# A change to a kernel

A Trainium2 kernel in Tile. Each change is traced through the code before it is run; then its result is given, and at the end why.

## The inputs

From the reference program:

~~~python
D_MODEL = 1024
BATCH = 1
SEQ = 512
DEPTH = 1
DEC_BATCH = 8
DEC_SEQ = 4
PAST_LEN = 256
PAGE_SIZE = 128
D_CONV = 512
CONV_WIDTH = 3
N_HEADS = 8
HEAD_DIM = 64
D_ATTN = N_HEADS * HEAD_DIM
Q_BLOCK = 128
N_GROUPS = 4
EXPERTS_PER_GROUP = 4
N_EXPERTS = N_GROUPS * EXPERTS_PER_GROUP
TOP_K = 2
D_EXPERT = 512
LN_EPS = 1e-5
DEEPNORM_ALPHA = (2 * DEPTH) ** 0.25
DEEPNORM_BETA = (8 * DEPTH) ** -0.25
N_IN = 3 * D_CONV + 3 * D_ATTN + N_HEADS + 2 * D_MODEL
SPLIT_POINTS = (D_CONV, 2 * D_CONV, 3 * D_CONV,
                3 * D_CONV + D_ATTN, 3 * D_CONV + 2 * D_ATTN, 3 * D_CONV + 3 * D_ATTN,
                3 * D_CONV + 3 * D_ATTN + N_HEADS, 3 * D_CONV + 3 * D_ATTN + N_HEADS + D_MODEL)
kernel_name = 'hybrid_conv_fox_hmoe_decode_step'
_drawn_inputs = setup_inputs
def setup_inputs(seed: int = 0) -> dict:
    key = jax.random.key(seed)
    ks = jax.random.split(key, 24)
    n_pages = PAST_LEN // PAGE_SIZE
    n_used = DEC_BATCH * n_pages
    n_pool = n_used + (n_used + 3) // 4
    f32 = jnp.float32
    nrm = lambda k, shape, s: jax.random.normal(k, shape, f32) * s
    page_table = jax.random.permutation(ks[0], n_pool)[:n_used].reshape(DEC_BATCH, n_pages).astype(jnp.int32)
    return {
        'x_prompt': nrm(ks[1], (BATCH, SEQ, D_MODEL), 1.0),
        'x_sample': nrm(ks[2], (DEC_BATCH, DEC_SEQ, D_MODEL), 1.0),
        'cache_k': nrm(ks[3], (DEPTH, n_pool, PAGE_SIZE, N_HEADS, HEAD_DIM), 1.0),
        'cache_v': nrm(ks[4], (DEPTH, n_pool, PAGE_SIZE, N_HEADS, HEAD_DIM), 1.0),
        'cache_logf': jax.nn.log_sigmoid(3.0 + nrm(ks[5], (DEPTH, n_pool, PAGE_SIZE, N_HEADS), 1.0)),
        'state_conv': nrm(ks[6], (DEPTH, DEC_BATCH, CONV_WIDTH - 1, D_CONV), 0.5),
        'page_table': page_table,
        'w_in': nrm(ks[7], (DEPTH, D_MODEL, N_IN), D_MODEL ** -0.5),
        'b_f': 3.0 + nrm(ks[8], (DEPTH, N_HEADS), 0.5),
        'conv_w': nrm(ks[9], (DEPTH, CONV_WIDTH, D_CONV), 0.5),
        'w_conv_out': nrm(ks[10], (DEPTH, D_CONV, D_MODEL), D_CONV ** -0.5),
        'w_attn_out': nrm(ks[11], (DEPTH, D_ATTN, D_MODEL), D_ATTN ** -0.5),
        'w_o': nrm(ks[12], (DEPTH, D_MODEL, D_MODEL), DEEPNORM_BETA * D_MODEL ** -0.5),
        'ln1_g': 1.0 + nrm(ks[13], (DEPTH, D_MODEL), 0.05),
        'ln1_b': nrm(ks[14], (DEPTH, D_MODEL), 0.02),
        'w_group': nrm(ks[15], (DEPTH, D_MODEL, N_GROUPS), D_MODEL ** -0.5),
        'w_router': nrm(ks[16], (DEPTH, D_MODEL, N_EXPERTS), D_MODEL ** -0.5),
        'w1': nrm(ks[17], (DEPTH, N_EXPERTS, D_MODEL, D_EXPERT), D_MODEL ** -0.5),
        'w3': nrm(ks[18], (DEPTH, N_EXPERTS, D_MODEL, D_EXPERT), D_MODEL ** -0.5),
        'w2': nrm(ks[19], (DEPTH, N_EXPERTS, D_EXPERT, D_MODEL), DEEPNORM_BETA * D_EXPERT ** -0.5),
        'ln2_g': 1.0 + nrm(ks[20], (DEPTH, D_MODEL), 0.05),
        'ln2_b': nrm(ks[21], (DEPTH, D_MODEL), 0.02),
    }
def setup_inputs(seed=0):
    import zlib
    import numpy as np
    out = dict(_drawn_inputs(seed))
    spreads = {}
    factors = {'cache_logf': 4.753, 'ln2_b': 2.755}
    for name, (base, spread) in spreads.items():
        noise = np.random.default_rng([zlib.crc32(name.encode()), seed]).standard_normal(out[name].shape)
        drawn = base * np.exp(spread * noise) if base else spread * noise
        out[name] = __import__('jax').numpy.asarray(drawn.astype(out[name].dtype))
    for name, factor in factors.items():
        out[name] = (out[name] * factor).astype(out[name].dtype)
    return out
~~~

## The kernel

This version passes the check below. Parts that the changes do not touch are left out, as marked.

~~~python
from contextlib import ExitStack
import concourse.bass as bass
import concourse.tile as tile
from concourse import mybir
from concourse._compat import with_exitstack
from concourse.masks import make_identity
import concourse._compat as _compat
def _quiet(msg, *args, **kwargs):
    kwargs.pop("level", None)
_compat.warn_once_per_call_stack = _quiet
_compat.log.warn_once_per_call_stack = _quiet
F32 = mybir.dt.float32
F32R = mybir.dt.float32r
BF = mybir.dt.bfloat16
F16 = mybir.dt.float16
I32 = mybir.dt.int32
AF = mybir.ActivationFunctionType
ALU = mybir.AluOpType
AX = mybir.AxisListType.X
PSUM = bass.MemoryType.PSUM
D = 1024
NPR = 512
NSM = 32
T = NPR + NSM
HT = T // 2
NT = 5
NH = 8
HD = 64
PG = 128
NE = 16
NG = 4
EG = 4
NR = NG + NE
DE = 512
EPS = 1e-5
ALPHA = 2.0 ** 0.25
CAP = 96
BIG = 1.0e30
FAR = 1024.0
NRB = 2
NPRE = 6
UN0 = 2
SB = 3
NE0 = 2
TAIL = """add01 mean0- square0- add11 mean1- square1- add20 add21 mean2- square2- inverse0- factor0p norm_pool0-
# ... lines 46 to 48 left out
WB = 4
KC = 2
ORDER = (4, 0, 1, 2, 3)
RING = ["pre"] * NPRE + ["rawb"] * NRB + ["raw"] * 2 + ["half"] * 6
LAG = 2
MID = 4
FIRST = (1, 2, 3, 0, 4)
WARM = 8
HOLDO = 1
WS = 1
XF = 3
QK0 = 5
QK1 = 4
WX = 1
WU = 1
XW = 3
CW = 3
X1Q = "gggaa"
ACQ = "gggaa"
AQ0 = 3
PE0 = 2
P0 = 1000
PM = 2
ZPE = (3, 4)
AHEAD = 5
THR0 = 16
YB = 2
NXG = 3
VW = 260
LATE = (15, 16, 17)
ACTU = (13, 14)
C_XC, C_BG, C_CG, C_Q, C_K, C_V, C_FG, C_GA, C_GB = 0, 512, 1024, 1536, 2048, 2560, 3072, 3080, 4104
@with_exitstack
def layer_kernel(ctx: ExitStack, tc: tile.TileContext, i_, o_):
# ... lines 83 to 88 left out
    cf_rows = i_["cache_logf"].rearrange("l n p h -> (l n) (p h)")
    n_rows = ck_rows.shape[0]
    n_pool = cf_rows.shape[0]
    st_rows = i_["state_conv"].rearrange("l n r c -> (l n r) c")
    ptab = i_["page_table"]
# ... lines 94 to 112 left out
    def rows_of(t):
        return 128 if t < 4 else NSM
    x1d = tc.dram_tile([T, D], F32, name="x1d")
    acc = tc.dram_tile([T, D], F32, name="acc")
    cdr = tc.dram_tile([NH, NPR], F32, name="cdr")
    const = ctx.enter_context(tc.tile_pool(name="const", bufs=1))
    base_p = ctx.enter_context(tc.tile_pool(name="basep", bufs=1))
    psum = ctx.enter_context(tc.tile_pool(name="psum", bufs=1, space=PSUM))
    ph1 = ExitStack()
    p1 = ph1.enter_context(tc.tile_pool(name="p1", bufs=1))
    pha = ExitStack()
    pa = pha.enter_context(tc.tile_pool(name="pa", bufs=1, side="right"))
    def half(name, shape, dt=F32):
        return base_p.tile(shape, dt, name=name, tag="half", bufs=6)
    def halves_of(name, shape, dt=F32):
        return [half(f"{name}{a}", shape, dt) for a in range(2)]
    def ps_mm(name):
        return psum.tile([128, 2, 512], F32, name=name, tag="mm", bufs=2)
    def ps_s(name):
        return psum.tile([128, 512], F32, name=name, tag="s", bufs=2)
    def ps_t(name):
        return psum.tile([128, 4, 128], F32, name=name, tag="t", bufs=1)
    def ps_o(name):
        return psum.tile([128, 4, 128], F32, name=name, tag="o", bufs=1)
    def split(src, shape, name, eng=None):
        h = base_p.tile(shape, F32R, name=name + "h", tag="wh", bufs=WB)
        l = base_p.tile(shape, F32R, name=name + "l", tag="wl", bufs=WB)
        nc.scalar.activation(h, src, AF.Copy)
        (eng or nc.vector).tensor_sub(l, src, h.bitcast(F32))
        return h, l
    def mm3(out, ah, al, bh, bl, first, last):
        mm(out, al, bh, start=first, stop=False)
        mm(out, ah, bl, start=False, stop=False)
        return mm(out, ah, bh, start=False, stop=last)
    onesb = const.tile([128, 128], BF, name="onesb")
    nc.vector.memset(onesb, 1.0)
    wake = ps_s("wake")
    for a in range(WARM):
        mm(wake, onesb, onesb.unsqueeze(1).to_broadcast([128, 4, 128]), start=True, stop=True)
    ident = const.tile([128, 128], F32, name="ident")
    make_identity(nc, ident)
    def f8(name, dt=F32, shape=None):
        return p1.tile(shape or [128, 4, T], dt, name=name, tag="f8", bufs=5)
    def raw_tile(name, w=256):
        return base_p.tile([128, 8, w], F32, name=name, tag="raw", bufs=2)
    def raw_in(c0, name, w=256):
        r = raw_tile(name, w)
        raw_ins.append(nc.sync.dma_start(r, w_in[:, :, c0:c0 + w]))
        return r
    raw_ins = []
    xa = [f8(f"xa{a}", shape=[128, 2, D]) for a in range(3)]
    def x_in(t):
        n = rows_of(t)
        nc.sync.dma_start(xa[t // 2][:n, t % 2], x_p[t * 128:(t + 1) * 128, :] if t < 4 else x_s)
    x_in(0)
    rv = [raw_tile("wv0", VW)]
    for a in range(2):
        nc.sync.dma_start(rv[0][:, 4 * a:4 * a + 4], w_in[:, 4 * a:4 * a + 4, C_V:C_V + VW])
    x_in(1)
    x_in(2)
    x_in(3)
    x_in(4)
    rv.append(raw_in(C_V + VW, "wv1", VW))
    bfb = pa.tile([128, NH], F32, name="bfb")
    nc.gpsimd.dma_start(bfb, i_["b_f"].to_broadcast([128, NH]))
    cw = p1.tile([128, 3, 4], F32, name="cw")
    nc.gpsimd.dma_start(cw, i_["conv_w"].rearrange("l j (f p) -> p (l j) f", p=128),
                        allow_slow_non_contiguous=True)
    st_sb = p1.tile([16, 512], F32, name="st_sb", tag="stsb")
    nc.gpsimd.dma_start(st_sb, st_rows)
    ptb = pa.tile([128, 16], I32, name="ptb")
    nc.gpsimd.dma_start(ptb, ptab.rearrange("n j -> (n j)").unsqueeze(0).to_broadcast([128, 16]))
    pt16 = pa.tile([16, 1], I32, name="pt16")
    for j in range(2):
        nc.gpsimd.dma_start(pt16[8 * j:8 * j + 8, :], ptab[:, j:j + 1])
    wrr = const.tile([128, 8, NR], F32, name="wrr")
    nc.gpsimd.dma_start(wrr[:, :, :NG], w_g)
    nc.gpsimd.dma_start(wrr[:, :, NG:], w_r)
    gb = const.tile([128, 2, 8], F32, name="gb")
# ... lines 192 to 196 left out
    def x_feat(t):
        n = rows_of(t)
        cs = slice(t * 128, t * 128 + n)
        pm = [ps_t("xT"), ps_o("xT")]
        for k in range(8):
            nc.tensor.transpose(pm[k // 4][:, k % 4, :n], xa[t // 2][:n, t % 2, k * 128:(k + 1) * 128], ident[:n, :n])
        done = [nc.scalar.activation(xth[a][:, :, cs], pm[a][:, :, :n], AF.Copy) for a in range(2)]
        done += [nc.vector.tensor_sub(xtl[a][:, :, cs], pm[a][:, :, :n], xth[a][:, :, cs].bitcast(F32))
                 for a in range(2)]
        if t == NT - 1:
            for a in range(2):
                nc.vector.tensor_copy(smp[:, 4 * a:4 * a + 4], pm[a][:, :, :n])
        return done
    smp = pa.tile([128, 8, NSM], F32, name="smp")
    sel = const.tile([128, NSM], F32, name="sel")
    halves = [(0, slice(0, HT)), (1, slice(HT, T))]
    def sample_rows(name, smp, w_of, n, part):
        pm = ps_mm(name)
        for i in range(2):
            for c in range(4):
                k = 2 * c + i
                mm(pm[32 * c:32 * c + 32, 0, :n], smp[:, k], w_of(k), start=i == 0, stop=i == 1,
                   skip_group_check=True)
        nc.scalar.activation(part[:, :n], pm[:, 0, :n], AF.Copy)
        mm(pm[:NSM, 1, :n], sel, part[:, :n], start=True, stop=True)
        return pm[:NSM, 1, :n]
    v = pa.tile([128, NT, 512], F32, name="v")
    zf = pa.tile([128, NT, NH], F32, name="zf")
    nc.gpsimd.memset(zf[:, 4], 0.0)
    xs = [x_feat(0)]
    x0 = xs[0]
    nc.vector.tensor_reduce(sel, ident.rearrange("p (c j) -> p j c", c=4), axis=AX, op=ALU.add)
    for un in range(2):
        hl = []
        for a in (0, 3, 6):
            with ExitStack() as st:
                if un or a:
                    for i in x0[1::2]:
                        st.enter_context(tc.issue_after(i.ins))
                hl.append(split(rv[un][:, a:min(a + 3, 8)], [128, min(3, 8 - a), VW], "wv"))
        def w_of(k):
            return hl[k // 3][0][:, k % 3], hl[k // 3][1][:, k % 3]
        for t in (range(NT) if un == 0 else (4, 0, 1, 2, 3)):
            n = rows_of(t)
            if un == 0 and t + 1 < NT and t:
                xs.append(x_feat(t + 1))
                x0 = xs[min(t + 1, XW)]
            if t < 4:
                pm = ps_mm("pv")
                ts = slice(t * 128, t * 128 + n)
                for k in range(8):
                    if (un, t, k) == (0, 0, XF):
                        xs.append(x_feat(1))
                        x0 = xs[min(1, XW)]
                    mm3(pm[:n, 0, :VW], xth[k // 4][:, k % 4, ts], xtl[k // 4][:, k % 4, ts], *w_of(k), k == 0, k == 7)
                pv = pm[:n, 0, :VW]
            else:
                part = pa.tile([128, VW], F32, name="vpart", tag="at_t", bufs=2)
                pv = sample_rows("pvs", smp, lambda k: rv[un][:, k], VW, part)
            if un == 0:
                nc.scalar.activation(v[:n, t, :VW], pv, AF.Copy)
            else:
                nc.scalar.activation(v[:n, t, VW:], pv[:, :512 - VW], AF.Copy)
                nc.vector.tensor_add(zf[:n, t], pv[:, 512 - VW:], bfb[:n])
    nc.gpsimd.dma_start(vp_o.rearrange("(t p) c -> p t c", p=128), v[:, :4])
    nc.gpsimd.dma_start(vs_o, v[:NSM, 4])
    zz = zf.rearrange("p t h -> p (t h)")
    lft = pa.tile([128, NT, NH], F32, name="lft")
    def fs(name):
        return pa.tile([128, NT * NH], F32, name=name)
    az, ez, u, lu = fs("az"), fs("ez"), fs("uz"), fs("lu")
    nc.scalar.activation(az, zz, AF.Abs)
    nc.scalar.activation(ez, az, AF.Exp, scale=-1.0)
    nc.vector.tensor_scalar(u, ez, 1.0, None, op0=ALU.add)
    ln_done = nc.scalar.activation(lu, u, AF.Ln)
    wtab = const.tile([128, 1], F32, name="wtab")
    if WX:
        with tc.issue_after(ln_done.ins):
            nc.scalar.activation(wtab, az[:, 0:1], AF.Exp, scale=0.0)
    nc.vector.tensor_scalar(lu, lu, 1e-30, None, op0=ALU.add)
    nc.vector.tensor_scalar(u, u, 1.0, 1e-30, op0=ALU.subtract, op1=ALU.add)
    nc.vector.reciprocal(u, u)
    nc.vector.tensor_mul(lu, lu, u)
    nc.vector.tensor_mul(lu, lu, ez)
    nc.vector.scalar_tensor_tensor(lft.rearrange("p t h -> p (t h)"), zz, 0.0, lu, op0=ALU.min, op1=ALU.subtract)
    nc.gpsimd.dma_start(fp_o.rearrange("(t p) h -> p t h", p=128), lft[:, :4])
    nc.gpsimd.dma_start(fs_o, lft[:NSM, 4])
    held = ExitStack()
    held.enter_context(tc.issue_after(xs[CW][-1].ins))
    identb = const.tile([128, 128], BF, name="identb")
    nc.vector.tensor_copy(identb, ident)
    ones = pa.tile([128, 288], F32, name="ones")
    nc.gpsimd.memset(ones, 1.0)
    upto = pa.tile([128, 128], F32, name="upto")
    nc.gpsimd.affine_select(upto, ones[:, :128], pattern=[[1, 128]], compare_op=ALU.is_ge, fill=0.0,
                            base=0, channel_multiplier=-1)
    upto4 = pa.tile([NSM, NSM], F32, name="upto4")
    nc.gpsimd.affine_select(upto4.rearrange("p (n q) -> p n q", q=4),
                            upto[:NSM, :NSM].rearrange("p (n q) -> p n q", q=4), pattern=[[-4, 8], [0, 4]],
                            compare_op=ALU.is_ge, fill=0.0, base=0, channel_multiplier=1)
    cmask = pa.tile([128, 128], BF, name="cmask")
# ... lines 298 to 300 left out
    later = pa.tile([128, 128], F32, name="later")
    nc.gpsimd.affine_select(later, ones[:, :128], pattern=[[-1, 128]], compare_op=ALU.is_gt, fill=0.0,
                            base=0, channel_multiplier=1)
    before = const.tile([128, 128], BF, name="before")
    nc.gpsimd.affine_select(before, ones[:, :128], pattern=[[1, 128]], compare_op=ALU.is_gt, fill=0.0,
                            base=0, channel_multiplier=-1)
    rsel = pa.tile([NH, 4, NH, 4], F32, name="rsel")
# ... lines 308 to 310 left out
    prow = const.tile([128, 1], I32, name="prow")
    nc.gpsimd.iota(prow, pattern=[[0, 1]], base=0, channel_multiplier=1)
    pcol = const.tile([128, 1], F32, name="pcol")
    nc.vector.tensor_copy(pcol, prow)
    slot = const.tile([128, CAP], BF, name="slot")
    nc.gpsimd.iota(slot, pattern=[[1, CAP]], base=1, channel_multiplier=0,
                   allow_small_or_imprecise_dtypes=True)
    rn = pa.tile([128, 2], F32, name="rn")
    rni = pa.tile([128, 2], I32, name="rni")
# ... lines 320 to 322 left out
    coln = p1.tile([128, 2, 8, 4], F32, name="coln", tag="trc", bufs=2)
# ... lines 324 to 327 left out
    smask = pa.tile([128, 2, 32], BF, name="smask")
    for g in range(2):
        a = p1.tile([128, 32], F32, name="sma", tag="tra", bufs=2)
        b = p1.tile([128, 32], F32, name="smb", tag="trb", bufs=2)
        nc.vector.tensor_scalar(a, coln[:, 0].rearrange("p a b -> p (a b)"), -4.0 * g, rn[:, 0:1],
                                op0=ALU.add, op1=ALU.is_equal)
        nc.vector.tensor_scalar(b, coln[:, 1].rearrange("p a b -> p (a b)"), rn[:, 1:2], None,
                                op0=ALU.is_le)
        nc.vector.tensor_mul(a, a, b)
        nc.vector.tensor_scalar(smask[:, g], a, 1.0, BIG, op0=ALU.subtract, op1=ALU.mult)
    pgi = pa.tile([128, 16], I32, name="pgi")
# ... lines 339 to 341 left out
    def page(rows, x, slot_):
        nc.gpsimd.indirect_dma_start(out=pages[slot_ // 4][:, slot_ % 4], out_offset=None, in_=rows,
                                     in_offset=bass.IndirectOffsetOnAxis(ap=pgi[:, x:x + 1], axis=0))
    for x in range(8):
        page(ck_rows, x, x)
    def proj_steps(wh, wl, box, name="pj"):
        pm = ps_mm(name)
        for hf, cs in halves:
            for k in range(8):
                mm3(pm[:, hf, :HT], wh[:, k], wl[:, k], xth[k // 4][:, k % 4, cs], xtl[k // 4][:, k % 4, cs], k == 0, k == 7)
                if k == 3:
                    yield
            if hf == 0:
                yield
        box.append(pm[:, :, :HT])
    def proj(wh, wl):
        box = []
        for _ in proj_steps(wh, wl, box):
            pass
        return box[0]
    def h2(ap):
        return ap.rearrange("p (a b) -> p a b", a=2)
    def cols(raw, c, name):
        return split(raw[:, :, c * 128:(c + 1) * 128], [128, 8, 128], name)
    qT, kT = f8("qT"), f8("kT")
    def qk_steps(un):
        raws = [raw_in(c0 + 256 * un, "wqk") for c0 in (C_Q, C_K)]
        for c in range(2):
            for dst, raw, sc in ((qT, raws[0], HD ** -0.5), (kT, raws[1], 1.0)):
                box = []
                yield from proj_steps(*cols(raw, c, "wqk"), box)
                nc.scalar.activation(h2(dst[:, 2 * un + c]), box[0], AF.Copy, scale=sc)
                yield
    stT = p1.tile([128, 4, 16], F32, name="stT")
    ych, ycl = f8("ych", F32R), f8("ycl", F32R)
    ctl = p1.tile([128, 4, 2 + 16], F32, name="ctl")
    def conv_steps():
        for un in range(2):
            rc = raw_in(C_CG + 256 * un, "wcg")
            rx = raw_in(C_XC + 256 * un, "wxc")
            rb = None
            vs = []
            for c in range(2):
                f = 2 * un + c
                box = []
                yield from proj_steps(*cols(rc, c, "wcg"), box)
                cg = p1.tile([128, T], F32, name="cg", tag="tra", bufs=2)
                nc.scalar.activation(h2(cg), box[0], AF.Copy)
                yield
                box = []
                yield from proj_steps(*cols(rx, c, "wxc"), box)
                pm = box[0]
                U = p1.tile([128, 2 + NPR + 48], F32, name="U", tag="trb", bufs=2)
# ... lines 395 to 401 left out
                V = p1.tile([128, T], F32, name="V", tag="trc", bufs=2)
                Vs = V[:, NPR:].rearrange("p (n q) -> p n q", q=4)
                nc.vector.tensor_scalar(V[:, :NPR], U[:, 0:NPR], cw[:, 0, f:f + 1], None, op0=ALU.mult)
                nc.vector.tensor_scalar(Vs, Us[:, :, 0:4], cw[:, 0, f:f + 1], None, op0=ALU.mult)
                for j in (1, 2):
                    nc.vector.scalar_tensor_tensor(V[:, :NPR], U[:, j:j + NPR], cw[:, j, f:f + 1], V[:, :NPR],
# ... lines 408 to 411 left out
                nc.vector.tensor_copy(ctl[:, f, 2:].rearrange("p (n r) -> p n r", r=2), Us[:, :, 4:6])
                vs.append(V)
                yield
            rb = raw_in(C_BG + 256 * un, "wbg")
            for c in range(2):
                f = 2 * un + c
                box = []
                yield from proj_steps(*cols(rb, c, "wbg"), box)
                V = vs[c]
                nc.vector.tensor_mul(h2(V), h2(V), box[0])
                nc.scalar.activation(ych[:, f], V, AF.Copy)
                nc.vector.tensor_sub(ycl[:, f], V, ych[:, f].bitcast(F32))
                yield
    def run(gen, n=10 ** 9):
        for _ in range(n):
            if next(gen, run) is run:
                return
# ... lines 429 to 437 left out
    cq = pa.tile([128, 4, NH], F32, name="cq")
    nc.vector.tensor_copy(cq.rearrange("p t h -> p (t h)"), cpv[:, :32])
    esb = pa.tile([NH, NSM], F32, name="esb")
# ... lines 441 to 444 left out
    nege = pa.tile([NH, NSM], F32, name="nege")
    nc.vector.tensor_scalar(nege, esb, -1.0, None, op0=ALU.mult)
    run(first_qk, QK1)
    sps = ps_o("sps")
    for f in range(4):
        nc.tensor.transpose(sps[:, f, :16], st_sb[:, f * 128:(f + 1) * 128], ident[:16, :16])
    nc.vector.tensor_copy(stT, sps[:, :, :16])
    cqT = ps_t("cqT")
    for t in range(4):
        nc.tensor.transpose(cqT[:NH, t], cq[:, t], ident)
    cc = p1.tile([NH, NPR], F32, name="cc", tag="stsb")
    nc.vector.tensor_copy(cc, cqT[:NH].rearrange("p a b -> p (a b)"))
    nc.gpsimd.dma_start(cdr, cc)
    run(first_qk)
    def later_steps():
        yield from qk_steps(1)
        yield from conv_steps()
    rest = later_steps()
    OT = f8("OT")
    ckbs = {}
    qks = {}
    def scores(pr, i):
        if i == 0:
            ckbs[pr] = pa.tile([128, 2, NPR], F32, name="ckb", tag="ckb", bufs=2)
            for hh in range(2):
                nc.gpsimd.dma_start(ckbs[pr][:, hh], cdr[2 * pr + hh:2 * pr + hh + 1, :].to_broadcast([128, NPR]))
        if i == 1:
            h_ = base_p.tile([128, 2, NPR], F32R, name="qkh", tag="wh", bufs=WB)
            l_ = base_p.tile([128, 2, NPR], F32R, name="qkl", tag="wl", bufs=WB)
            for a, src in enumerate((qT, kT)):
                nc.scalar.activation(h_[:, a], src[:, pr, :NPR], AF.Copy)
                nc.vector.tensor_sub(l_[:, a], src[:, pr, :NPR], h_[:, a].bitcast(F32))
            qks[pr] = (h_, l_)
        n = 128 * (i + 1)
        nm = pa.tile([128, 3, 2], F32, name="nm", tag="nm", bufs=4)
        out = []
        for hh in range(2):
            rs = slice(64 * hh, 64 * hh + 64)
            S = ps_s("S")
            if i == 0:
                mm(S[:, :n], qT[rs, pr, :n], kT[rs, pr, :n], start=True, stop=False, skip_group_check=True)
            else:
                h_, l_ = qks[pr]
                a, b = (slice(i * 128, n), slice(0, n))
# ... lines 489 to 493 left out
            tt = pa.tile([128, 512], F32, name="at_t", tag="at_t", bufs=2)
            nc.vector.scalar_tensor_tensor(tt[:, :n], S[:, :n], cq[:, i, h:h + 1], ckbs[pr][:, hh, :n],
                                           op0=ALU.add, op1=ALU.subtract)
            nc.vector.tensor_reduce(nm[:, 0, hh:hh + 1], tt[:, :n], axis=AX, op=ALU.max, negate=True)
            pp = pa.tile([128, 512], F32, name="at_p", tag="at_p", bufs=4)
            nc.scalar.activation(pp[:, :n], tt[:, :n], AF.Exp, bias=nm[:, 0, hh:hh + 1],
                                 accum_out=nm[:, 1, hh:hh + 1])
            out.append(pp)
        nc.vector.reciprocal(nm[:, 2], nm[:, 1])
        for hh in range(2):
            nc.vector.tensor_scalar(out[hh][:, :n], out[hh][:, :n], nm[:, 2, hh:hh + 1], None, op0=ALU.mult)
        return out
    def weights_t(i, pp):
        ptp = ps_mm("ptp")
        for hh in range(2):
            for j in range(i + 1):
                nc.tensor.transpose(ptp[:, hh, j * 128:(j + 1) * 128], pp[hh][:, j * 128:(j + 1) * 128], ident)
        pt = pa.tile([128, 2, 512], F32, name="at_pt", tag="at_pt", bufs=2)
        n = 128 * (i + 1)
        nc.scalar.activation(pt[:, :, :n], ptp[:, :, :n], AF.Copy)
        return pt
    def values(pr, i, pt):
        po = (ps_t if i % 2 else ps_o)("po")[:, 0]
        for j in range(i + 1):
            for hh in range(2):
                h = 2 * pr + hh
                mm(po[64 * hh:64 * hh + 64], v[:, j, h * HD:(h + 1) * HD], pt[:, hh, j * 128:(j + 1) * 128],
                   start=j == 0, stop=j == i, skip_group_check=True)
        nc.scalar.activation(OT[:, pr, i * 128:(i + 1) * 128], po, AF.Copy)
    jobs = [(pr, i) for pr in range(4) for i in range(4)]
    pp = scores(*jobs[0])
    for x, (pr, i) in enumerate(jobs):
        if x == 13:
            lg = pa.tile([16, PG, NH], F32, name="lg", tag="ckb", bufs=2)
            nc.gpsimd.indirect_dma_start(out=lg.rearrange("p a b -> p (a b)"), out_offset=None, in_=cf_rows,
                                         in_offset=bass.IndirectOffsetOnAxis(ap=pt16[:, 0:1], axis=0))
        run(rest, 1)
        nxt = scores(*jobs[x + 1]) if x + 1 < len(jobs) else None
        pt = weights_t(i, pp)
        run(rest, 1)
# ... lines 534 to 537 left out
    for h in range(NH):
        nc.tensor.transpose(lpv[:, h], lg[:, :, h], ident[:16, :16])
    lt = pa.tile([128, 16, NH], F32, name="lt", tag="lt")
    nc.vector.tensor_copy(lt.rearrange("p x h -> p h x"), lpv)
# ... lines 542 to 547 left out
    dd = pa.tile([128, 2, 64], F32, name="dd", tag="dd")
    nc.vector.tensor_copy(dd, dps[:, 0].rearrange("p (a b) -> p a b", a=2))
    for g in range(2):
        tg = NPR + 16 * g
        qbd = pa.tile([128, 4, 4, 32], F32, name="qbd", tag="at_t", bufs=2)
# ... lines 553 to 559 left out
        eqr = pa.tile([NH, 4, NH, 4], F32, name="eqr", tag="eqr")
# ... lines 561 to 564 left out
        dde = pa.tile([128, 2, 32, 4], F32, name="dde", tag="dde")
# ... lines 566 to 568 left out
        S = ps_s("Ss")
# ... lines 570 to 574 left out
        for j in range(2):
            mm(S[:, j * 128:(j + 1) * 128], dde[:, j].rearrange("p a b -> p (a b)"), ident, start=j == 0, stop=False,
               skip_group_check=True)
        for x in range(8):
            n, j = x // 2, x % 2
            kps = (ps_t if x % 2 else ps_o)("kps")
            for pr in range(4):
                nc.tensor.transpose(kps[:, pr], pages[x // 4][:, x % 4, pr * 128:(pr + 1) * 128], ident)
            page(cv_rows, 8 * g + x, x)
            kt = pa.tile([128, 4, 128], F32, name="kt", tag="at_pt", bufs=2)
            nc.scalar.activation(kt, kps, AF.Copy)
            run(rest, 1)
            for pr in range(4):
# ... lines 588 to 590 left out
        nm = pa.tile([128, 3], F32, name="nms", tag="nm", bufs=4)
        nc.vector.tensor_reduce(nm[:, 0:1], S[:, :288], axis=AX, op=ALU.max, negate=True)
        pp = pa.tile([128, 288], F32, name="sp", tag="at_t", bufs=2)
        nc.scalar.activation(pp, S[:, :288], AF.Exp, bias=nm[:, 0:1], accum_out=nm[:, 1:2])
        nc.vector.reciprocal(nm[:, 2:3], nm[:, 1:2])
        if WS and g == 1:
            nc.scalar.activation(wtab, nm[:, 1:2], AF.Sigmoid, scale=0.0)
        run(rest, 2)
        ptp = ps_t("sptp")
        for j in range(2):
            nc.tensor.transpose(ptp[:, j], pp[:, j * 128:(j + 1) * 128], ident)
        nc.tensor.transpose(ptp[:NSM, 2], pp[:, 256:288], ident)
        pt = pa.tile([128, 3, 128], F32, name="spt", tag="at_pt", bufs=2)
        nc.vector.tensor_copy(pt[:, :2], ptp[:, :2])
# ... lines 605 to 615 left out
        so = pa.tile([128, 512], F32, name="so", tag="at_p", bufs=4)
        nc.vector.tensor_scalar(so, po, nm[:, 2:3], None, op0=ALU.mult)
        run(rest, 1)
        sot = ps_t("sot")
        for pr in range(4):
            nc.tensor.transpose(sot[:, pr], so[:, pr * 128:(pr + 1) * 128], ident)
        sov = sot.rearrange("p a (n h q) -> p a n h q", n=4, h=NH)
        ov = OT[:, :, tg:tg + 16].rearrange("p a (n q) -> p a n q", q=4)
# ... lines 624 to 629 left out
    for t in range(NT):
# ... lines 631 to 634 left out
        ko = pa.tile([128, 4, 128], F32, name="ko", tag="at_pt", bufs=2)
# ... lines 636 to 643 left out
    cpo = p1.tile([2, 512], F32, name="cpo", tag="tra", bufs=2)
# ... lines 645 to 649 left out
    cso = p1.tile([16, 512], F32, name="cso", tag="tra", bufs=2)
    cso_last = nc.vector.tensor_copy(cso, cps[:16].rearrange("p a b -> p (a b)"))
    nc.gpsimd.dma_start(cs_o, cso)
    def raw_4k(src, name, tag="raw"):
        r = base_p.tile([128, 4, 512], F32, name=name, tag=tag, bufs=2)
        nc.sync.dma_start(r, src)
        return r
    pha.close()
    pr_p = ctx.enter_context(tc.tile_pool(name="prp", bufs=1, side="right"))
    loads = []
    ring = {"n": 0, "p": 0, "e": []}
    ring_order = RING
    def raw_e(src, name):
        if ring["e"]:
            return ring["e"].pop(0)
        return raw_load(src, name)
    def raw_load(src, name):
# ... lines 667 to 670 left out
        elif kind == "pre":
            r = pr_p.tile([128, 4, 512], F32, name=name, tag="pre", bufs=NPRE)
        elif kind == "raw":
            r = base_p.tile([128, 4, 512], F32, name=name, tag="raw", bufs=2)
        else:
            r = p2.tile([128, 4, 512], F32, name=name, tag="rawb", bufs=NRB)
# ... lines 677 to 688 left out
        if ring["n"] > THR0:
            tc.add_manual_dep(ld.ins, loads[-1 - AHEAD].ins.name,
# ... lines 691 to 695 left out
    def branch(w_out, c_gate, sh, sl, first):
        late = []
        def output(f, e, wh, wl, c):
            m = mix[f // 4][:, f % 4]
            py = ps_mm("py")
            for hf, cs in halves:
                for k in range(4):
                    mm3(py[:, hf, :HT], wh[:, k, c * 128:(c + 1) * 128], wl[:, k, c * 128:(c + 1) * 128],
                        sh[:, k, cs], sl[:, k, cs], k == 0, k == 3)
            if first:
                nc.vector.tensor_mul(h2(m), h2(e), py[:, :, :HT])
            else:
                nc.vector.tensor_mul(h2(e), h2(e), py[:, :, :HT])
                nc.vector.tensor_add(m, m, e)
        for un in range(4):
# ... lines 711 to 716 left out
            for c in range(2):
# ... lines 718 to 720 left out
                e = p1.tile([128, T], F32, name="sg", tag=("tra", "trb", "trc")[f % 3], bufs=2)
# ... lines 722 to 748 left out
    p2 = ctx.enter_context(tc.tile_pool(name="p2", bufs=1))
    msm = p2.tile([128, 8, NSM], F32, name="msm", tag="soh", bufs=2)
# ... lines 751 to 754 left out
    for b in range(NXG):
        xgs.append(p2.tile([128, D], F32, name=f"xg{b}"))
# ... lines 757 to 762 left out
    def lnw(i, w):
        for a, nm_ in enumerate((f"ln{i}_g", f"ln{i}_b")):
            nc.sync.dma_start(w[a], i_[nm_].to_broadcast([128, D]))
        return w
    wr3 = p2.tile([128, 2, 8, 32], F32, name="wr3", tag="xgh", bufs=1)
# ... lines 768 to 772 left out
    def small(name, shape, dt=F32):
        return p2.tile([128] + shape, dt, name=name)
    def bc(ap, k):
        return ap.unsqueeze(len(ap.shape)).to_broadcast(list(ap.shape) + [k])
# ... lines 777 to 788 left out
    stt = p2.tile([128, NT, 2, 6], F32, name="stt")
    mvs = p2.tile([128, NT, 5], F32, name="mvs")
    def ln_stats(z, n, t, a):
        nc.vector.bn_stats(stt[:n, t, a], z[:n, a * 512:(a + 1) * 512])
    def ln_scale(n, t):
        m = mvs[:n, t]
        nc.vector.bn_aggr(m[:, 0:2], stt[:n, t])
        i = nc.vector.tensor_scalar(m[:, 2:3], m[:, 1:2], EPS, None, op0=ALU.add)
        nc.scalar.activation(m[:, 2:3], m[:, 2:3], AF.Sqrt)
        nc.vector.reciprocal(m[:, 3:4], m[:, 2:3])
        return m, i
    warm = p2.tile([128, 1], F32, name="warm")
    nc.vector.memset(warm, 1.0)
    def warm_sqrt():
        nc.scalar.activation(warm, warm, AF.Sqrt)
# ... lines 804 to 808 left out
    lpart = p2.tile([128, NT, 128], F32, name="lpart", tag="xgl", bufs=1)
# ... lines 810 to 813 left out
    def parts_of(x, n, cm=None):
# ... lines 815 to 819 left out
        zT = p2.tile([128, 4, 128], F32, name="zT", tag=("hh", "hl")[x % 2], bufs=1)
# ... lines 821 to 833 left out
        dv = p2.tile([128, 5, 4, 4], F32, name="dv", tag="dv", bufs=2)
# ... lines 835 to 848 left out
    def ln1_out(x):
# ... lines 850 to 852 left out
        x1 = p2.tile([128, D], F32, name="x1", tag="y", bufs=YB)
# ... lines 854 to 879 left out
    for n in range(2):
        cs = slice(n * 512, (n + 1) * 512)
        hl = []
# ... lines 883 to 886 left out
        for x in (FIRST if n == 0 else range(NT)):
            t = order[x]
            if (n, x) == (0, 3):
                ones2 = p2.tile([128, 128], F32, name="ones2", tag="soh", bufs=2)
                nc.gpsimd.memset(ones2, 1.0)
                wsum = p2.tile([128, 2, 32], F32, name="wsum", tag="dv", bufs=2)
# ... lines 893 to 906 left out
            else:
                part = p2.tile([128, 512], F32, name="opart", tag="su", bufs=1)
# ... lines 909 to 911 left out
            if n == 1:
                sc, agg_last = ln_scale(m, t)
                cm = p2.tile([128, NR], F32, name="cm", tag="cm", bufs=2)
# ... lines 915 to 921 left out
                def both(x=x, cm=cm):
                    parts_of(x, 1, cm)
                    if x < NT - 1:
                        ln1_out(x)
# ... lines 926 to 937 left out
    def onehots(e):
        oh = p2.tile([128, NT, CAP], BF, name="soh", tag="soh", bufs=2)
        nc.vector.tensor_tensor(oh, slot.unsqueeze(1).to_broadcast([128, NT, CAP]), bc(pos[:, :, e], CAP),
                                op=ALU.is_equal)
        onehot[e] = oh
        return oh
    def to_index(e, me):
        return nc.vector.tensor_scalar(gix[:CAP, e:e + 1], me, FAR, None, op0=ALU.add)
    def place(e):
        pmt = ps_s("pmt")
        oh = onehots(e)
        for x in range(NT):
            mm(pmt[:CAP, :5], oh[:, x], mv[:, x, e], start=x == 0, stop=x == NT - 1)
        me = p2.tile([CAP, 1], F32, name="me", tag="me", bufs=2)
        nc.vector.tensor_reduce(me, pmt[:CAP, 0:2], axis=AX, op=ALU.add)
        to_index(e, me)
        nc.vector.tensor_reduce(gat[:CAP, e:e + 1], pmt[:CAP, 2:5], axis=AX, op=ALU.add)
    def gather(e):
        return nc.gpsimd.indirect_dma_start(out=xgs[e % NXG][:CAP], out_offset=None, in_=x1d,
                                     in_offset=bass.IndirectOffsetOnAxis(ap=gix[:CAP, e:e + 1], axis=0),
                                     bounds_check=T - 1, oob_is_err=False)
    def place_early(e):
        oh = onehots(e)
        pm0 = ps_s("pm0")
        for x in range(NT):
            mm(pm0[:CAP, :1], oh[:, x], tokh[:, x:x + 1], start=x == 0, stop=x == NT - 1)
        return to_index(e, pm0[:CAP, :1]), gather(e)
    def gates_early(e):
        oh = onehot[e]
        pg0 = ps_s("pg0")
        for x in range(NT):
            mm(pg0[:CAP, :3], oh[:, x], mv[:, x, e, 2:5], start=x == 0, stop=x == NT - 1)
        nc.vector.tensor_reduce(gat[:CAP, e:e + 1], pg0[:CAP, :3], axis=AX, op=ALU.add)
# ... lines 971 to 981 left out
    pick = p2.tile([128, NT, NE], F32, name="pick", tag="dv", bufs=2)
    m1, m2, gm = small("m1", [NT]), small("m2", [NT]), small("gm", [NT])
    nc.vector.tensor_mul(pick, oh1, el)
    nc.vector.tensor_reduce(m1, pick, axis=AX, op=ALU.add)
    nc.vector.tensor_mul(pick, oh2, el)
    nc.vector.tensor_reduce(m2, pick, axis=AX, op=ALU.add)
    ge = small("ge", [NT, 4])
    nc.vector.tensor_mul(ge, goh, gl)
    nc.vector.tensor_reduce(gm, ge, axis=AX, op=ALU.add)
# ... lines 991 to 993 left out
    nc.vector.tensor_reduce(pg, ge, axis=AX, op=ALU.add)
# ... lines 995 to 1008 left out
    gr = p2.tile([128, NT, NE], F32, name="gr", tag="dv", bufs=2)
# ... lines 1010 to 1023 left out
    nc.vector.tensor_reduce(pmax, pos.rearrange(flat), axis=AX, op=ALU.max)
# ... lines 1025 to 1030 left out
    def pieces(raw, name):
        out = []
        for b in range(2):
            ring["p"] += 1
            pool = ring["p"] <= PE0 or (ring["p"] > P0 and ring["p"] % PM == 0)
            with ExitStack() as st:
                if not pool and ring["p"] <= 8:
                    st.enter_context(tc.issue_after(gix0.ins))
                out.append(split(raw[:, 2 * b:2 * b + 2], [128, 2, 512], name, nc.gpsimd if pool else None))
        return out
    def x_t(e):
        xh = p2.tile([128, 8, CAP], F32R, name="xgh", tag="xgh", bufs=1)
        xl = p2.tile([128, 8, CAP], F32R, name="xgl", tag="xgl", bufs=1)
        for q in range(2):
            pp = (ps_t if q == 0 else ps_o)("xgT")
            for k in range(4):
                nc.tensor.transpose(pp[:, k, :CAP], xgs[e % NXG].rearrange("c (p k) -> c k p", k=8)[:CAP, 4 * q + k],
                                    ident[:CAP, :CAP])
            sl = slice(4 * q, 4 * q + 4)
            nc.scalar.activation(xh[:, sl], pp[:, :, :CAP], AF.Copy)
            nc.vector.tensor_sub(xl[:, sl], pp[:, :, :CAP], xh[:, sl].bitcast(F32))
        return xh, xl
    def up(e, i, pab, xh, xl):
        for a in range(2):
            raw = raw_e((w1, w3)[i][:, e, 4 * a:4 * a + 4], "we")
            hl = pieces(raw, "we")
            for kk in range(4):
                k = 4 * a + kk
                wh, wl = hl[kk // 2]
                mm3(pab[:CAP, i], xh[:, k], xl[:, k], wh[:, kk % 2], wl[:, kk % 2], k == 0, k == 7)
    def glu(pab):
        su = p2.tile([CAP, 512], F32, name="su", tag="su", bufs=1)
        nc.scalar.activation(su, pab[:CAP, 0], AF.Silu)
        nc.vector.tensor_mul(su, su, pab[:CAP, 1])
        return su
    def h_t(su, tag=None):
# ... lines 1067 to 1069 left out
        if tag:
            both = p2.tile([128, 8, CAP], F32R, name="hhl", tag=tag, bufs=1)
            hh, hl_ = both[:, :4], both[:, 4:]
        else:
            hh = p2.tile([128, 4, CAP], F32R, name="hh", tag="hh", bufs=1)
            hl_ = p2.tile([128, 4, CAP], F32R, name="hl", tag="hl", bufs=1)
# ... lines 1076 to 1080 left out
    def down_pieces(e, n):
        return pieces(raw_e(w2[:, e, :, n * 512:(n + 1) * 512], "wd"), "wd")
    def down_mm(py, hl, hh, hl_, ks=range(4)):
        for k in ks:
            wh, wl = hl[k // 2]
            pe_last.append(mm3(py[:CAP], hh[:, k], hl_[:, k], wh[:, k % 2], wl[:, k % 2], k == 0, k == 3))
    def down_half(e, n, hh, hl_):
        hl = down_pieces(e, n)
        py = ps_s("py")
        down_mm(py, hl, hh, hl_)
        return py[:CAP]
    def down(e, hh, hl_):
        y = p2.tile([CAP, D], F32, name="y", tag="y", bufs=YB)
        for n in range(2):
            py = down_half(e, n, hh, hl_)
            nc.scalar.activation(y[:, n * 512:(n + 1) * 512], py, AF.Copy, scale=gat[:CAP, e:e + 1])
        nc.gpsimd.indirect_dma_start(out=acc, out_offset=bass.IndirectOffsetOnAxis(ap=gix[:CAP, e:e + 1], axis=0),
                                     in_=y, in_offset=None, bounds_check=T - 1, oob_is_err=False,
                                     compute_op=ALU.add)
    E0 = NE - KC
    yhl, ohT = {}, {}
    def onehots_t(e):
        if not ohT:
            ohT["all"] = pr_p.tile([CAP, KC, NT, 128], F32R, name="ohT", tag="pre", bufs=NPRE)
        ohp = psum.tile([CAP, NT, 128], BF, name="ohp", tag="o", bufs=1)
        for x in range(NT):
            nc.tensor.transpose(ohp[:, x], onehot[e][:, x], identb)
        ohT[e] = ohT["all"][:, e - E0]
        nc.vector.tensor_copy(ohT[e], ohp)
    def keep_half(e, n, py):
        cs = slice(n * 512, (n + 1) * 512)
        yh, yl = yhl[e][:, 0, cs], yhl[e][:, 1, cs]
        return (nc.scalar.activation(yh, py, AF.Copy, scale=gat[:CAP, e:e + 1]),
                nc.vector.scalar_tensor_tensor(yl, py, gat[:CAP, e:e + 1], yh.bitcast(F32), op0=ALU.mult,
                                               op1=ALU.subtract))
    def down_kept(e, hh, hl_):
        yhl[e] = p2.tile([CAP, 2, D], F32R, name="yhl", tag="rawb", bufs=NRB)
        for n in range(2):
            keep_half(e, n, down_half(e, n, hh, hl_))
# ... lines 1120 to 1157 left out
    def z_load(x):
        t = order[x]
        if x % 2 == 0:
            zt.append(pr_p.tile([128, 2, D], F32, name="z", tag="pre", bufs=NPRE))
        m = rows_of(t)
        z = zt[-1][:m, x % 2]
        nc.sync.dma_start(z, acc[t * 128:t * 128 + m, :])
    def z_part(x, e, ns=(0, 1)):
        m = rows_of(order[x])
        for n in ns:
            cs = slice(n * 512, (n + 1) * 512)
            mm(pz[x][n][:m], ohT[e][:, x, :m], yhl[e][:, 1, cs], start=e == E0, stop=False)
            pe_last.append(mm(pz[x][n][:m], ohT[e][:, x, :m], yhl[e][:, 0, cs], start=False,
                              stop=e == NE - 1 and x not in ZPE))
    pz = {}
    def z_bank(x):
        if x == 2:
            pz[x] = [(ps_t, ps_o)[n]("pz2").rearrange("p a b -> p (a b)") for n in range(2)]
        elif x == SB:
            pz[x] = [ps_s("pz3") for n in range(2)]
        else:
            p = ps_mm("pz")
            pz[x] = [p[:, n] for n in range(2)]
        for e in range(E0, NE - 1):
            z_part(x, e)
# ... lines 1183 to 1186 left out
    lw = pr_p.tile([128, 2, D], F32, name="lnw", tag="pre", bufs=NPRE)
    ln_g, ln_b = lnw(2, [lw[:, a] for a in range(2)])
    nc.scalar.activation(warm[:CAP], su[:, 0:1], AF.Sqrt, scale=0.0)
    junk = p2.tile([128, D], F32, name="junk", tag="y", bufs=YB)
    ws = [p2.tile([128, 8], F32, name=f"ws{t}") for t in range(NT)]
    eps2 = p2.tile([128, 1], F32, name="eps2")
    nc.gpsimd.memset(eps2, EPS / ALPHA ** 2)
    class Rows:
        def __init__(self, t, z, keep=lambda i: i):
            m = rows_of(t)
            self.t, self.m, self.z, self.keep = t, m, z[:m], keep
            self.s, self.nm, self.q, self.r, self.v, self.f, self.s2, self.nf = (ws[t][:m, a:a + 1] for a in range(8))
        def half(self, n):
            return self.z[:, n * 512:(n + 1) * 512]
        def add(self, n, pz):
            self.keep(nc.vector.scalar_tensor_tensor(self.half(n), self.half(n), 1.0, pz[n][:self.m], op0=ALU.mult,
                                                     op1=ALU.add, accum_out=(self.s, self.s2)[n]))
        def copy(self, n, pz):
            self.keep(nc.scalar.activation(self.half(n), pz[n][:self.m], AF.Copy, accum_out=(self.s, self.s2)[n]))
        def mean(self):
            self.keep(nc.vector.tensor_scalar(self.nm, self.s, self.s2, -1.0 / D, op0=ALU.add, op1=ALU.mult))
        def square(self):
            self.keep(nc.scalar.activation(junk[:self.m], self.z, AF.Square, bias=self.nm, accum_out=self.q))
            self.keep(nc.scalar.activation(self.r, self.q, AF.Sqrt, bias=eps2[:self.m], scale=1.0 / D))
        def inverse(self):
            self.keep(nc.vector.reciprocal(self.r, self.r))
        def factor(self, eng):
            k = self.keep
            k(eng.tensor_scalar(self.v, self.q, 1.0 / D, EPS / ALPHA ** 2, op0=ALU.mult, op1=ALU.add))
            if eng is nc.vector:
                self.inverse()
            if eng is nc.vector:
                k(eng.scalar_tensor_tensor(self.f, self.v, self.r, self.r, op0=ALU.mult, op1=ALU.mult))
            else:
                k(eng.tensor_mul(self.f, self.v, self.r))
                k(eng.tensor_mul(self.f, self.f, self.r))
            k(eng.tensor_scalar(self.f, self.f, -0.5, 1.5, op0=ALU.mult, op1=ALU.add))
            k(eng.tensor_mul(self.f, self.f, self.r))
        def gain(self):
            self.keep(nc.vector.scalar_tensor_tensor(self.z, self.z, self.nm, ln_g[:self.m], op0=ALU.add,
                                                     op1=ALU.mult))
        def offset(self):
            self.keep(nc.vector.scalar_tensor_tensor(self.z, self.z, self.f, ln_b[:self.m], op0=ALU.mult,
                                                     op1=ALU.add))
        def offset_half(self, n):
            self.keep(nc.vector.scalar_tensor_tensor(self.half(n), self.half(n), self.f,
                                                     ln_b[:self.m, n * 512:(n + 1) * 512], op0=ALU.mult, op1=ALU.add))
            dst = y_p[self.t * 128:(self.t + 1) * 128, n * 512:(n + 1) * 512]
            self.keep((nc.sync, nc.scalar)[n].dma_start(dst, self.half(n)))
        def scale(self):
            self.keep(nc.scalar.activation(self.z, self.z, AF.Copy, scale=self.f))
        def offset_pool(self):
            self.keep(nc.gpsimd.tensor_add(self.z, self.z, ln_b[:self.m]))
        def norm_pool(self):
            self.keep(nc.gpsimd.tensor_mul(self.nf, self.nm, self.f))
            self.keep(nc.gpsimd.tensor_scalar(self.z, self.z, self.f, self.nf, op0=ALU.mult, op1=ALU.add))
        def gain_pool(self):
            self.keep(nc.gpsimd.tensor_mul(self.z, self.z, ln_g[:self.m]))
        def out(self, eng=nc.sync):
            self.keep(eng.dma_start(y_p[self.t * 128:(self.t + 1) * 128, :] if self.t < 4 else y_s, self.z))
    rows = [Rows(t, zt[x // 2][:, x % 2], tc.keep_in_program_order) for x, t in enumerate(order)]
    e = NE - 1
    yhl[e] = p2.tile([CAP, 2, D], F32R, name="yhl", tag="rawb", bufs=NRB)
    py = ps_s("py")
    down_mm(py, down_pieces(e, 0), *ht2)
    keep_half(e, 0, py[:CAP])
    py = ps_s("py")
# ... lines 1254 to 1256 left out
        hl = down_pieces(e, 1)
# ... lines 1258 to 1289 left out
    with tc.If(top > CAP):
        for e in range(E0, NE):
            yo = p2.tile([CAP, D], F32, name="yo", tag="xgl", bufs=1)
# ... lines 1293 to 1303 left out
        with tc.For_i(0, NE, 1) as e:
            gov = p2.tile([128, NT], F32, name="gov")
# ... lines 1306 to 1313 left out
            for n in range(2):
                wt = base_p.tile([128, 1, 4, 512], F32, name="wt2", tag="raw", bufs=2)
                nc.sync.dma_start(wt, w2[:, bass.ds(e, 1), :, n * 512:(n + 1) * 512])
                wdn.append(wt)
            for t in range(NT):
                m = rows_of(t)
                xt = p2.tile([128, D], F32, name="xt", tag="xgl", bufs=1)
                nc.sync.dma_start(xt[:m], x1d[t * 128:t * 128 + m, :])
                xT = p2.tile([128, 8, 128], F32, name="xoT", tag="xgh", bufs=1)
# ... lines 1323 to 1332 left out
                su = p2.tile([128, 512], F32, name="suo", tag="su", bufs=1)
# ... lines 1334 to 1338 left out
                hT = p2.tile([128, 4, 128], F32, name="hoT", tag="hh", bufs=1)
# ... lines 1340 to 1357 left out
_INS = ['x_prompt', 'x_sample', 'cache_k', 'cache_v', 'cache_logf', 'state_conv', 'page_table',
        'w_in', 'b_f', 'conv_w', 'w_conv_out', 'w_attn_out', 'w_o', 'ln1_g', 'ln1_b',
        'w_group', 'w_router', 'w1', 'w3', 'w2', 'ln2_g', 'ln2_b']
_OUTS = [((1, 512, 1024), 'float32'), ((8, 4, 1024), 'float32'),
# ... lines 1362 to 1364 left out
def kernel(**inputs):
# ... lines 1366 to 1372 left out
    for name in _INS:
        a = _np.ascontiguousarray(inputs[name])
        arrays[f"in_{name}_dram"] = a
        ins[name] = nc.dram_tensor(f"in_{name}_dram", a.shape, _mybir.dt.from_np(a.dtype), kind="ExternalInput").ap()
    for i, (shape, dtype) in enumerate(_OUTS):
        dt = _mybir.dt.from_np(_np.dtype(dtype))
        outs.append(nc.dram_tensor(f"out_{i}_dram", shape, dt, kind="ExternalOutput").ap())
# ... lines 1380 to 1384 left out
~~~

## The check

Each version is built for the chip and then run in the instruction-level simulator with its race detector on. The run must end, and the outputs must be finite and agree with the reference within bounds. A version can fail by a data race, a semaphore race, a deadlock, NaN or inf, wrong values, a read of memory that it has not written, or a refusal by the build. The simulator fills memory that was never written with NaN and refuses most reads of bytes that still belong to an earlier tile. Tile gives a tile its slot at its first write; tiles of one tag take their slots in the order in which the code first writes them, while other ready work may be reordered; a deadlock over slots is found when the kernel is built.

## Change 1, to the kernel above

~~~diff
--- before.py
+++ after.py
@@ -57,6 +57,7 @@
 HOLDO = 1
 WS = 1
 XF = 3
+RV = (0,3)
 QK0 = 5
 QK1 = 4
 WX = 1
@@ -134,10 +135,13 @@
         return psum.tile([128, 4, 128], F32, name=name, tag="t", bufs=1)
     def ps_o(name):
         return psum.tile([128, 4, 128], F32, name=name, tag="o", bufs=1)
-    def split(src, shape, name, eng=None):
+    def split(src, shape, name, eng=None, rnd=None):
         h = base_p.tile(shape, F32R, name=name + "h", tag="wh", bufs=WB)
         l = base_p.tile(shape, F32R, name=name + "l", tag="wl", bufs=WB)
-        nc.scalar.activation(h, src, AF.Copy)
+        if rnd:
+            rnd.tensor_copy(h, src)
+        else:
+            nc.scalar.activation(h, src, AF.Copy)
         (eng or nc.vector).tensor_sub(l, src, h.bitcast(F32))
         return h, l
     def mm3(out, ah, al, bh, bl, first, last):
@@ -225,7 +229,6 @@
     nc.gpsimd.memset(zf[:, 4], 0.0)
     xs = [x_feat(0)]
     x0 = xs[0]
-    nc.vector.tensor_reduce(sel, ident.rearrange("p (c j) -> p j c", c=4), axis=AX, op=ALU.add)
     for un in range(2):
         hl = []
         for a in (0, 3, 6):
@@ -233,7 +236,8 @@
                 if un or a:
                     for i in x0[1::2]:
                         st.enter_context(tc.issue_after(i.ins))
-                hl.append(split(rv[un][:, a:min(a + 3, 8)], [128, min(3, 8 - a), VW], "wv"))
+                hl.append(split(rv[un][:, a:min(a + 3, 8)], [128, min(3, 8 - a), VW], "wv",
+                                rnd=nc.vector if un == 0 and a in RV else None))
         def w_of(k):
             return hl[k // 3][0][:, k % 3], hl[k // 3][1][:, k % 3]
         for t in (range(NT) if un == 0 else (4, 0, 1, 2, 3)):
@@ -285,6 +289,7 @@
     held.enter_context(tc.issue_after(xs[CW][-1].ins))
     identb = const.tile([128, 128], BF, name="identb")
     nc.vector.tensor_copy(identb, ident)
+    nc.vector.tensor_reduce(sel, ident.rearrange("p (c j) -> p j c", c=4), axis=AX, op=ALU.add)
     ones = pa.tile([128, 288], F32, name="ones")
     nc.gpsimd.memset(ones, 1.0)
     upto = pa.tile([128, 128], F32, name="upto")
~~~

### Trace

1. The diff, hunk by hunk.
 - `RV = (0,3)`: a new module constant, a tuple of chunk starts.
 - `split` gains `rnd=None`. When it is set, `rnd.tensor_copy(h, src)` writes the "wh" tile (F32R, WB = 4 slots) in place of the ScalarE copy.
 - `nc.vector.tensor_reduce(sel, ident...)` is removed from before the `for un in range(2)` loop.
 - The "wv" call of `split` passes `rnd=nc.vector if un == 0 and a in RV else None`.
 - The same `tensor_reduce` into `sel` (const pool, [128, 32] F32) is added after `nc.vector.tensor_copy(identb, ident)`, inside the `held` context.

2. `RV` and the conditional. With un = 0, a = 0 gives `nc.vector`, a = 3 gives `nc.vector` and a = 6 gives None. With un = 1, all three give None. The expression `a in RV` is a membership test on a tuple. Other callers (`cols`, `pieces`) pass at most four positional arguments, so `rnd` stays None for them and the ScalarE branch runs as before.

3. Is the VectorE copy legal? `src` is `rv[0][:, 0:3]`, F32 in SBUF, shape [128, 3, 260]. `h` is F32R in SBUF with the same shape. The neighbouring `tensor_sub` already writes F32R from VectorE into `l`, so the output dtype and memory are ones this engine writes in the same function. The copy has one tensor input, and both ends lie in SBUF. No PSUM bank is involved.

4. Does the copy need an order against the subtraction behind it? `tensor_sub(l, src, h.bitcast(F32))` reads `h` right after `tensor_copy` writes it, both on VectorE. The Trainium skill's VectorE page warns that the DRAIN does not make a same-engine read after write safe. Here `h` is a pool tile, the write and the read are traced, and Tile records a read-after-write dependency and emits the wait. That closes the pair.

5. Slots of "wh" and "wl". For un = 0 the order of first writes is h0, l0, h1, l1, h2, l2, three of four slots per tag. For un = 1 three more are asked for; the fourth slot is free and the others come back once the un = 0 matmuls have read them. The engine of the first write changes, but not the order or count. With un = 0 and a = 0 no `issue_after` is entered. With a = 3 the edges go to `x0[1::2]`, where x0 is `xs[0]`, already traced. No cycle appears.

6. Who writes `sel` before its first read? The handle is made by `sel = const.tile([128, NSM], F32, name="sel")`. Its only printed writer is the moved `tensor_reduce`.

7. The loop by hand. With un = 0, t runs 0, 1, 2, 3, 4. The first four take `if t < 4` and do not touch `sel`. At t = 4 the else branch runs `pv = sample_rows("pvs", smp, lambda k: rv[un][:, k], VW, part)`, which traces the matmul on `sel`. With un = 1 the order is (4, 0, 1, 2, 3), so the first trip reads `sel` again. Both reads are traced before the `fs` tiles, before `held` and before `identb`.

8. Could the scheduler bring the write forward? Dependencies follow the traced order of accesses. A write traced after two reads is a write-after-read, so it waits for them and cannot supply them. `held` further puts it behind `xs[CW][-1]` on VectorE. Does an omitted line write `sel` earlier? Lines 192 to 196 stand before `sel` is created, and from its creation to the loop every line is printed. The question therefore ends in a failure: the t = 4 matmul has a stationary operand with no bytes written and no slot given, since the slot comes with the first write.

9. The remaining place: `ident` is complete long before either position of the reduce, so the moved instruction itself has valid input. Its output layout is unchanged.

10. Weighing. The copy on VectorE, the slots and the order edges all close. The moved write does not: on every schedule, the matmul of un = 0, t = 4 reads `sel` before anything has written it. The fault is forecast to show as a read of unwritten memory at that operand. NaN carried into the sample rows of `v` is what would follow if that read were let through, so it ranks second.

Verdict before the run: it reads memory that it has not written, or goes out of bounds (chance of passing: 2 in 100).

### Result

The version read memory that it had not written, or went out of bounds.

~~~text
RuntimeError: Attempt to read data for sbuf tensor sel_126 (id: 25) accessed memory that's uninitialized
~~~

## Trying a fix

Steps 6 to 8 found this fault. The tensor `sel_126` in the message is the const tile `sel`, read by the matmul of `sample_rows` at un = 0, t = 4 before the moved `tensor_reduce`. A repair can trace that write before the loop, where `ident` is already complete.

~~~diff
--- before.py
+++ after.py
@@ -230,4 +230,5 @@
     xs = [x_feat(0)]
     x0 = xs[0]
+    nc.vector.tensor_reduce(sel, ident.rearrange("p (c j) -> p j c", c=4), axis=AX, op=ALU.add)
     for un in range(2):
         hl = []
@@ -290,5 +291,4 @@
     identb = const.tile([128, 128], BF, name="identb")
     nc.vector.tensor_copy(identb, ident)
-    nc.vector.tensor_reduce(sel, ident.rearrange("p (c j) -> p j c", c=4), axis=AX, op=ALU.add)
     ones = pa.tile([128, 288], F32, name="ones")
     nc.gpsimd.memset(ones, 1.0)
~~~

The reduce is traced before both of the loop's reads of `sel`, so each matmul waits for a finished write, as in the passing version. The VectorE rounding of chunks 0 and 3 stays. Its remaining risk is the value that VectorE gives an F32R output: if it rounds otherwise than ScalarE, `l` still takes the difference from the same `h`. Slot counts and first-write order are unchanged, so a second hidden fault looks unlikely. Chance of passing: 93 in 100.

The patched version passed the check.

The pass confirms that the early write of `sel` removes the error, and that the rounding of chunks 0 and 3 on VectorE stays within the bounds, since both remain in the patched version, which was not run on a chip. The patch cures the fault. It gives up one part of the change, the later place of the reduce; a place inside the loop before the un = 0, t = 4 trip would also be traced before the first read, and would keep part of that delay.

## Why change 1 failed

The rule that decides the case is that a tile's write must be traced before its first read; a write traced after its reads becomes a write-after-read, and Tile makes it wait for them. It comes from the code's order and Tile's tracking. Before the change, the reduce stood in front of the loop and so ahead of both of the loop's calls of `sample_rows`.

A run on a chip would go wrong too (not run): the matmul would multiply `part` by whatever bytes lay at `sel`, giving wrong sample rows of `v` and of `zf`. The order in the code settles this.

The trace in hindsight. Steps 6 to 8 decided it, and they hold. Step 8's "no slot given" rests on the rule that a slot comes with the first write; the message speaks only of memory that is not initialized. The result settles the choice in step 10 between an unwritten read and NaN. The message is the simulator's, so the build had accepted the VectorE copies and found no slot deadlock, which agrees with steps 3 and 5. The steps on `sel` rested on printed lines, apart from the definition of `mm`, which is left out. Step 2 spoke of the other callers of `split` but could name only the printed ones, `cols` and `pieces`; left-out lines may hold more.

To carry over. When a one-time setup write is moved later in Tile code, list every reader of that tile, those inside helpers such as `sample_rows` included, and check that the new place is traced before the first call that reaches one.
